# A change to a kernel

A Trainium2 kernel in raw Bass. Each change is traced through the code before it is run; then its result is given, and at the end why.

## The inputs

From the reference program:

~~~python
D_MODEL = 1024
BATCH = 1
SEQ = 256
DEPTH = 1
DEC_BATCH = 8
DEC_SEQ = 1
PAST_LEN = 2048
PAGE_SIZE = 128
N_META = 16
H_A = 4
DK_A = 128
DV_A = 128
D_A_K = H_A * DK_A
D_A_V = H_A * DV_A
H_B = 4
DK_B = 128
DV_B = 128
D_B_K = H_B * DK_B
D_B_V = H_B * DV_B
CONV_W = 4
D_CONV = 2 * D_B_K + D_B_V
CHUNK = 64
D_IN = 2 * D_A_K + 2 * D_A_V + D_CONV + 2 * H_B + D_B_V + 2 * D_MODEL
N_EXPERTS = 32
TOP_K = 4
D_FF = D_MODEL
SWIGLU_LIMIT = 7.0
SWIGLU_ALPHA = 1.702
MOE_BLOCK = 128
RMS_EPS = 1e-6
L2_EPS = 1e-6
kernel_name = "hgrn2_gdn_parallel_moe_step"
~~~

The reference program's inputs, by name, type and shape:

~~~text
x_prompt: float32 [1, 256, 1024]
x_sample: float32 [8, 1, 1024]
state_hgrn: float32 [1, 8, 4, 128, 128]
state_gdn: float32 [1, 8, 4, 128, 128]
state_conv: float32 [1, 8, 3, 1536]
meta_tokens: float32 [16, 1024]
lb_param: float32 [2, 512]
norm_mix: float32 [1, 1024]
w_in: float32 [1, 1024, 6152]
conv_w: float32 [1, 4, 1536]
a_log: float32 [1, 4]
dt_bias: float32 [1, 4]
hgrn_norm_w: float32 [1, 128]
gdn_norm_w: float32 [1, 128]
w_oa: float32 [1, 512, 1024]
w_ob: float32 [1, 512, 1024]
w_out: float32 [1, 1024, 1024]
norm_ffn: float32 [1, 1024]
w_router: float32 [1, 1024, 32]
b_router: float32 [1, 32]
w_gu: float32 [1, 32, 1024, 2048]
b_gu: float32 [1, 32, 2048]
w_down: float32 [1, 32, 1024, 1024]
b_down: float32 [1, 32, 1024]
norm_final: float32 [1024]
~~~

## The kernel

This version passes the check below. Parts that the changes do not touch are left out, as marked.

~~~python
import concourse.bass as bass
from concourse import mybir
from contextlib import ExitStack
F32 = mybir.dt.float32
BF16 = mybir.dt.bfloat16
I32 = mybir.dt.int32
U32 = mybir.dt.uint32
ALU = mybir.AluOpType
ACT = mybir.ActivationFunctionType
AX = mybir.AxisListType
RMS_EPS = 1e-6
L2_EPS = 1e-6
SWIGLU_LIMIT = 7.0
SWIGLU_ALPHA = 1.702
TOP_K = 4
def hybrid_decoder_step(nc, x_prompt, x_sample, state_hgrn, state_gdn, state_conv, meta_tokens, lb_param,
                        norm_mix, w_in, conv_w, a_log, dt_bias, hgrn_norm_w, gdn_norm_w, w_oa, w_ob, w_out,
                        norm_ffn, w_router, b_router, w_gu, b_gu, w_down, b_down, norm_final,
                        y_prompt, y_sample, hgrn_prompt, gdn_prompt, conv_prompt,
                        hgrn_sample, gdn_sample, conv_sample):
    _, SEQ, D = x_prompt.shape
    NS = x_sample.shape[0]
    NM = meta_tokens.shape[0]
    _, _, H, DK, DV = state_hgrn.shape
    CW = conv_w.shape[1]
    DC = state_conv.shape[3]
    NE = w_gu.shape[1]
    KT = D // 128
    FC = DC // 128
    S0 = 8
    SA = S0 + NM
    SE = SA + NS
    T = SE + SEQ
    TN = T - S0
    TQ = T - SA
    TP = 96
    NI = T // TP
    C = 32
    NCC = TP // C
    NCH = T // C
    TURN = [1, 2, 3, 4, 0, 5, 6, 7, 8]
    TURN_B = [1, 2, 3, 4, 5, 6, 7, 0, 8]
    HT = H * T
    CAP = 64
    NBX = NE + (TQ * TOP_K) // CAP
    NBT = NBX + 3
    XB = NBX - NE
    FAR = 8192.0
    SCALE = float(DK) ** -0.5
    HF = D // 2
    AB0 = 4 * H * DK + DC
    WCH = 512
    NCHUNK = (w_in.shape[2] - 2 * H) // WCH
    NRING = 3
    Q_, F_, I_, G_, QB_, KB_, VB_, Z_, GA_, GB_ = 0, 4, 8, 12, 16, 20, 24, 28, 32, 40
    NFT = 48
    ORDER = [4, 5, 6, 0, 1, 2, 3, 7, 8, 9, 10, 11]
    FILL = (33, 34, 35, 36, 37, 38, 39, 40, 41, 42)
    ONE_BANK = 44
    NEARLY = 24
    OA_FILL = ((4, 0), (4, 1), (5, 0), (5, 1), (6, 0), (7, 0), (8, 0), (8, 1))
    LAST_BANKS = ((5, 6), (0, 1), (2, 4))
    X_ROWS = (128, 128, SE)
    X_COL = (SE, SE + 128, 0)
    QUERY = (0, 3, 7, 8, 9, 10, 11)
    ROWS = (128, 128, NS)
    TILES = (2, 0, 1)
    PARTS = (0, 2, 1)
    TOK = (0, 128, 256)
    SMALL = 896
    DOWN0 = 16
    COMB0 = 26
    AHEAD = 4
    GU0 = 16
    ctx = ExitStack()
    with ctx:
        def sb(name, shape, dt=F32):
            return ctx.enter_context(nc.sbuf_tensor(name, shape, dt))
        def sem(name):
            return ctx.enter_context(nc.semaphore(name))
        def dram(name, shape, dt=F32):
            return nc.dram_tensor(name, shape, dt, kind="Internal").ap()
# ... lines 83 to 107 left out
        def wk(at, n, parts=128):
            return work[0:parts, at:at + n]
        def chunk_rows(at):
            return wk(at, NCH * 128).rearrange("p (n d) -> p n d", n=NCH)
        def chunk_blocks(at):
            return wk(at, NCH * C).rearrange("p (n t) -> p n t", n=NCH)
        kdA, vtA, kbe, kdB, vb = (chunk_rows(at) for at in (0, 1152, 3072, 4608, 7296))
        PT, AT, LT, MT, XT = (chunk_blocks(at) for at in (2304, 2592, 8448, 8736, 9024))
        v_new, v_new0 = wk(9312, 128), wk(9440, 128)
        o_sb, v0, sq_out = (wk(5760 + 128 * j, 128) for j in range(3))
        NP = NI * NCC * H
# ... lines 119 to 144 left out
        share = projf[:, 13312:13312 + TQ // 2].bitcast(BF16)
        ident_bf = projf[:, 13456:13520].bitcast(BF16)
        y_parts = [a.bitcast(BF16) for a in (projf[:, 12832:13088], featf[:, 512:768], featf[:, 768:1024])]
        xg = projf[:, 11904:12416]
# ... lines 149 to 154 left out
        x2h = projf[:, 0:NI * D].rearrange("p (i d) -> p i d", i=NI)
        x2_parts = [projf[:, a:a + 1536].bitcast(BF16).rearrange("p (q d) -> p q d", q=3) for a in (3072, 4608, 10368)]
        spA, spB = (wide[:, 2, 512 * j:512 * j + 512].rearrange("p (h v) -> p h v", h=H) for j in range(2))
        cv = [wk(3072 + 1536 * g, HT) for g in range(3)]
# ... lines 159 to 168 left out
        def small(n, dt=F32, parts=128):
            a = sm[0:parts, at[0]:at[0] + n]
            at[0] += n
            assert at[0] <= SMALL
            return a.bitcast(dt) if dt != F32 else a
# ... lines 174 to 191 left out
        def rsmall(n, dt=F32, parts=128):
            a = wr[0:parts, rt[0]:rt[0] + n]
            rt[0] += n
            assert rt[0] <= 3 * HT
            return a.bitcast(dt) if dt != F32 else a
# ... lines 197 to 225 left out
        ps = ctx.enter_context(nc.psum_tensor("ps", [128, 8, 512], F32))
        psf = ps[:].rearrange("p b n -> p (b n)")
        bank = lambda j: ps[:, j, :]
        pair_dram = dram("pair_dram", [NP, C, C])
        inv_dram = dram("inv_dram", [NP, C, C])
        sg = {name: sem(name) for name in """
# ... lines 232 to 245 left out
            woa_in wob_in wout_in wout2_in wout_lo_used merged_ready oab_done mix_done x2_ready
            x2_summed x2_normed x2_high x2_rest x2_mid x2_low x2_turned xTa_ready xTb_ready lg_done sel_made route_in x2_root bias_in nfin_in
            route_consts top_exp rank_done cnt_done
            hot_built rows_picked rows_taken y_rest y_mid y_split hots_built share_turned
# ... lines 250 to 268 left out
        def first_col(n):
            return SA if ORDER[n // 4] in QUERY else S0
        class Steps:
            def __init__(self, eng, name):
                self.eng, self.own, self.count = eng, sg[name], 0
            def __call__(self, ins):
                self.count += 1
                ins.then_inc(self.own, 1)
                self.eng.wait_ge(self.own, self.count)
            def tell(self, ins, name, n=1):
                own, count = mark[name] if name in mark else (sg[name], n)
                ins.then_inc(own, 1)
                self.eng.wait_ge(own, count)
# ... lines 282 to 289 left out
            def win_load(n):
                c = ORDER[n]
                col = WCH * c + (2 * H if WCH * c >= AB0 else 0)
                if n >= NRING:
                    sp.wait_ge(sg["ptile_done"], 4 * (n - NRING + 1))
                src = w_in[0, :, col:col + WCH].rearrange("(k p) n -> p k n", p=128)
                if n:
                    sp.dma_start(win_buf[n % NRING], src).then_inc(sg[f"win_in{n % NRING}"], 16)
                else:
                    sp.dma_start(win_buf[0][:, 0:4], src[:, 0:4]).then_inc(sg["win_half"], 16)
                    sp.dma_start(win_buf[0][:, 4:KT], src[:, 4:KT]).then_inc(sg["win_in0"], 16)
# ... lines 301 to 346 left out
            def gu_rows(e, q):
                src = w_gu[0, e, 256 * q:256 * q + 256, :] if isinstance(e, int) else \
                    w_gu[0][bass.ds(e, 1), 256 * q:256 * q + 256, :].rearrange("a p n -> (a p) n")
                return src.rearrange("(p a) n -> p a n", a=2)
            def spare_load(e, q):
                sp.dma_start(spare[q], gu_rows(e, q)).then_inc(sg[f"spare_in{q}"], 16)
            def gu_load2(e, q):
                sp.dma_start(ring[:, 2 * q:2 * q + 2, :], gu_rows(e, q)).then_inc(w_arrived[2 * q], 16)
            def down_load(e, q):
                src = w_down[0, e, 512 * q:512 * q + 512, :] if isinstance(e, int) else \
                    w_down[0][bass.ds(e, 1), 512 * q:512 * q + 512, :].rearrange("a p n -> (a p) n")
                sp.dma_start(ring[:, KT + 2 * q:KT + 2 * q + 2, :].rearrange("p s (j n) -> p s j n", j=2),
                             src.rearrange("(p s j) n -> p s j n", p=128, s=2)).then_inc(w_arrived[KT + 2 * q], 16)
            def spare_down(e, q):
                src = w_down[0][bass.ds(e, 1), 512 * q:512 * q + 512, :].rearrange("a p n -> (a p) n")
                sp.dma_start(spare[q].rearrange("p s (j n) -> p s j n", j=2),
                             src.rearrange("(p s j) n -> p s j n", p=128, s=2)).then_inc(sg[f"spare_in{q}"], 16)
            def gu_loads(b, e):
                for q in range(KT // 2):
                    sp.wait_ge(sg["gu_used"], GU0 + 8 * b - 8 + 2 * q + 2)
                    sp.dma_start(ring[:, 2 * q:2 * q + 2, :], gu_rows(e, q)) \
                        .then_inc(sg[f"late_in{q}"] if q < 2 else w_arrived[2 * q], 16)
            def down_loads(b, e):
                for q in range(2):
                    sp.wait_ge(sg["down_used"], DOWN0 + 4 * b - 4 + 2 * q + 2)
                    down_load(e, q)
# ... lines 373 to 389 left out
            def behind_pass(b, first, last):
                for q in range(KT // 2):
                    sp.wait_ge(sg["gu_used"], GU0 + 8 * b + 2 * q + 2)
                    if q < 2:
                        first(b + 2, q)
                    else:
                        gu_load2(b + 1, q)
                if last:
                    down_loads(b, b)
# ... lines 399 to 411 left out
            def expert(b):
                return sp.value_load(blke[0:1, bass.ds(b, 1)], min_val=0, max_val=NE - 1)
# ... lines 414 to 433 left out
        def _(pool):
            L = Steps(pool, "pool_step")
            gp = nc.gpsimd
            def masked(out, pattern, base, mult, op=ALU.is_ge, fill=0.0):
                L(gp.affine_select(out=out, in_=out, compare_op=op, fill=fill, base=base, pattern=pattern,
                                   channel_multiplier=mult))
# ... lines 440 to 503 left out
            pool.wait_ge(sg["merged_ready"], KT)
            L(gp.tensor_copy(ident_bf, ident[:]))
            pool.wait_ge(sg["prompt_stored"], 32)
            for a in (rank, gate, lg, selm, m8):
                L(gp.memset(a, 0.0))
            gp.sem_inc(sg["route_consts"], 1)
            def pick(out, b, name):
                gp.tensor_copy(out, eh3[:, bass.ds(b, 1)].to_broadcast([3 * NE, CAP])).then_inc(sg[name], 1)
            pick(sel_gu, 0, "sel_gu_ready")
            pool.wait_ge(sg["rows_picked"], 1)
            for p in (1, 2):
                i = PARTS[p]
                r = ROWS[i]
                pool.wait_ge(sg["x2_high"], p + 1)
                L.tell(gp.tensor_tensor(x2h[0:r, i, :], x2h[0:r, i, :], x2_parts[i][0:r, 0, :], ALU.subtract), "x2_rest", p + 1)
            for p in (1, 2):
                i = PARTS[p]
                r = ROWS[i]
                pool.wait_ge(sg["x2_mid"], p + 1)
                L.tell(gp.tensor_tensor(x2_parts[i][0:r, 2, :], x2h[0:r, i, :], x2_parts[i][0:r, 1, :], ALU.subtract),
                       "x2_low", p + 1)
            pick(sel_dn, 0, "sel_dn_ready")
# ... lines 526 to 544 left out
        def _(pe):
# ... lines 546 to 607 left out
            def project(n0, n1):
                for n in range(n0, n1):
                    project_part(n, 0, KT)
            def turn_tokens(b0, src):
                for n in range(NCH):
                    for h in range(H):
                        last = mm(psf[C * h:C * h + C, 512 * b0 + DV * n:512 * b0 + DV * n + DV],
                                  proj[:, src + h, C * n:C * n + C], ident[:], start=True, stop=True)
                return last
# ... lines 617 to 634 left out
            HP = H * TP
# ... lines 636 to 679 left out
            turn_tokens(3, VB_).then_inc(mark["vB_turned"][0], 1)
            rows = [slice(C * h, C * h + C) for h in range(H)]
            cols = [slice(C * n, C * n + C) for n in range(NCH)]
            def sample_outer(r, keys, v_diag):
                for h in range(H):
                    last = mm(bank(h), keys[rows[h], 0, :], v_diag[rows[h], 512 * r:512 * r + 512], start=True, stop=True)
                return last
            def sample_read(b0):
                for b in range(NS):
                    for h in range(H):
                        last = mm(bank(b0)[rows[h], 0:DV], zq[:, h, b, :], states[:, H * b + h, :],
                                  start=b == 0, stop=b == NS - 1)
                return last
            def stepA_kv(n):
                for h in range(H):
                    last = mm(bank(h)[:, 0:DV], kdA[rows[h], n, :], vtA[rows[h], n, :], start=True, stop=True)
                last.then_inc(sg["stepA_done"], 1)
            def stepA_out(n, j):
                if j:
                    pe.wait_ge(sg["oA_scaled"], j)
                if n:
                    for h in range(H):
                        mm(bank(4)[rows[h], 0:DV], PT[rows[h], n, :], vtA[rows[h], n, :], start=True, stop=False)
                    for h in range(H):
                        last = mm(bank(4)[rows[h], 0:DV], proj[:, I_ + h, cols[n]], spA[:, h, :], start=False, stop=True)
                else:
                    last = sample_read(4)
                last.then_inc(sg["oA_done"], 1)
            def turnA(j):
                pe.wait_ge(sg["oA_scaled"], j + 1)
                if j:
                    pe.wait_ge(sg["gA_done"], j)
                tr(bank(5)[:, 0:128], o_sb, ident[:]).then_inc(sg["oA_turned"], 1)
            project_part(FILL[0], 0, 4)
            pe.wait_ge(*mark["kB_taken"])
            pe.wait_ge(*mark["vB_taken"])
            pe.wait_ge(*mark["stA_diag"])
            pe.wait_ge(*mark["stA_packed"])
            stepA_kv(0)
            project_part(FILL[0], 4, KT)
            for n in range(1, NCH):
                pe.wait_ge(sg["stateA_upd"], H * n)
                if n in (3, 4):
                    pe.wait_ge(sg["stA_added"], H * (n - 2))
                j = TURN.index(n)
                stepA_out(n, j)
                stepA_kv(n)
                if j:
                    turnA(j - 1)
                project_part(FILL[n], 0, 4)
                if n in (2, 3):
                    pe.wait_ge(sg["stateA_upd"], H * (n + 1))
                    sample_outer(n - 2, kdA, v_diag_A).then_inc(sg["stA_outer"], 1)
                project_part(FILL[n], 4, KT)
                if n == 4:
                    stepA_out(0, 4)
                    turnA(3)
            turnA(NCH - 1)
            def out_tile(b, w, g, m):
                for k in range(H):
                    last = mm(bank(b)[:, 0:TQ], w[:, k, 128 * m:128 * m + 128], proj[:, g + k, SA:T], start=k == 0, stop=k == H - 1)
                return last
            project(FILL[9], ONE_BANK)
            pe.wait_ge(sg["stateA_upd"], H * NCH)
            pe.wait_ge(sg["XT_in"], 16 * H)
            for n in range(NCH):
                for h in range(H):
                    last = mm(bank(h)[:, C * n:C * n + C], kbe[rows[h], n, :], XT[rows[h], n, :], start=True, stop=True)
            last.then_inc(mark["wT_done"][0], 1)
            def stepB_start(n):
                for h in range(H):
                    last = mm(bank(5)[rows[h], 0:DV], XT[rows[h], n, :], vb[rows[h], n, :], start=True, stop=n == 0)
                return last
            def attend(n, v):
                for h in range(H):
                    last = mm(bank(4)[rows[h], 0:DV], AT[rows[h], n, :], v[rows[h], :], start=False, stop=True)
                return last
            def turnB(j):
                pe.wait_ge(sg["oB_scaled"], j + 1)
                if j:
                    pe.wait_ge(sg["gB_done"], j)
                if j == 2:
                    pe.wait_ge(*mark["stB_delta"])
                tr(bank(6)[:, 0:128], o_sb, ident[:]).then_inc(sg["oB_turned"], 1)
            def fill(n, second):
                if n < 4:
                    project_part(ONE_BANK + n, 4 * second, 4 * second + 4)
                elif (n, second) in OA_FILL:
                    m = OA_FILL.index((n, second))
                    if m == 0:
                        pe.wait_ge(sg["bank_free"], 4 + NFT)
                        pe.wait_ge(sg["woa_in"], 16)
                    else:
                        pe.wait_ge(sg["oa_gated"], m)
                    out_tile(7, woa_sb, G_, m).then_inc(sg["oa_done"], 1)
            pe.wait_ge(sg["gA_done"], NCH)
            stepB_start(0).then_inc(sg["vnew_done"], 1)
            for n in range(NCH):
                j = TURN_B.index(n) if n else 0
                if n:
                    pe.wait_ge(sg["stateB_upd"], H * n)
                    if n == 1:
                        pe.wait_ge(*mark["wT_taken"])
                        pe.wait_ge(*mark["qdec_ready"])
                    for h in range(H):
                        last = mm(bank(5)[rows[h], 0:DV], wideh(1)[:, h, cols[n]], spB[:, h, :], start=False, stop=True)
                    last.then_inc(sg["vnew_done"], 1)
                    if j:
                        pe.wait_ge(sg["oB_scaled"], j)
                    for h in range(H):
                        mm(bank(4)[rows[h], 0:DV], proj[:, QB_ + h, cols[n]], spB[:, h, :], start=True, stop=False)
                fill(n, 0)
                if n >= 2:
                    turnB(n - 1 if n == 8 else n - 2)
                if n == 0:
                    pe.wait_ge(*mark["wT_taken"])
                if n in (5, 6):
                    pe.wait_ge(sg["stB_added"], H * (n - 4))
                pe.wait_ge(sg["vnew_taken"], n + 1)
                for h in range(H):
                    last = mm(bank(h)[:, 0:DV], kdB[rows[h], n, :], (v_new if n else v_new0)[rows[h], :], start=True, stop=True)
                last.then_inc(sg["kvB_done"], 1)
                if n:
                    attend(n, v_new).then_inc(sg["oB_done"], 1)
                if n + 1 < NCH:
                    stepB_start(n + 1)
                fill(n, 1)
                if n == 3:
                    pe.wait_ge(*mark["stB_decayed"])
                    pe.wait_ge(*mark["stB_packed"])
                    pe.wait_ge(sg["gB_done"], 2)
                    sample_read(6).then_inc(mark["stB_kS"][0], 1)
                if n in (4, 5):
                    pe.wait_ge(sg["stateB_upd"], H * (n + 1))
                    pe.wait_ge(*mark["stB_diag"])
                    sample_outer(n - 4, kdB, v_diag_B).then_inc(sg["stB_outer"], 1)
                if n == 7:
                    turnB(6)
                    pe.wait_ge(sg["oB_scaled"], 7)
                    sample_read(4).then_inc(sg["oB_done"], 1)
            turnB(NCH - 1)
            pe.wait_ge(sg["stateB_upd"], H * NCH)
            pe.wait_ge(sg["gB_done"], NCH)
            pe.wait_ge(sg["wob_in"], 16)
            for m in range(KT):
                if m == KT - 1:
                    pe.wait_ge(sg["oa_gated"], KT)
                out_tile(m, wob_sb, Z_, m).then_inc(sg["oab_done"], 1)
            pe.wait_ge(sg["merged_ready"], 4)
            pe.wait_ge(sg["wout_in"], 16)
            def w_mix(k, d0, n):
                return (wout_lo[:, k, :] if k < 4 else wout_hi[:, k - 4, :])[:, d0:d0 + n]
            def mix(i, j, k0, k1):
                for k in range(k0, k1):
                    last = mm(bank(4 * i + j), feat[:, k, SE + 128 * i:SE + 128 * i + 128], w_mix(k, 512 * j, 512),
                              start=k == 0, stop=k == KT - 1)
                if k1 == KT:
                    last.then_inc(sg["mix_done"], 1)
            def mix_samples(k0, k1):
                for k in range(k0, k1):
                    for g in range(4):
                        last = mm(bank(3)[C * g:C * g + NS, 0:256], feat[:, k, SA:SE], w_mix(k, 256 * g, 256),
                                  start=k == 0, stop=k == KT - 1)
                return last
            def turn_x2(i, j):
                pe.wait_ge(sg["x2_ready"], 2 * i + j + 2)
                for k in range(4 * j, 4 * j + 4):
                    last = tr(bank((6, 0)[i] + j)[:, 128 * (k % 4):128 * (k % 4) + 128],
                              x_tok[:, i, 128 * k:128 * k + 128], ident[:])
                last.then_inc(sg["x2_turned"], 1)
            def turn_samples():
                pe.wait_ge(sg["x2_ready"], 1)
                for k in range(KT):
                    last = tr(bank(2)[:, NS * k:NS * k + NS], x_tok[0:NS, 2, 128 * k:128 * k + 128], ident[0:NS, 0:NS])
                last.then_inc(sg["x2_turned"], 1)
            LOGIT_BANK = (6, 0, 2)
            def logits(p, k0=0, k1=KT):
                i = TILES[p]
                r = ROWS[i]
                if p == 0:
                    pe.wait_ge(*mark["w_rt_ready"])
                for k in range(k0, k1):
                    if k == 0:
                        pe.wait_ge(sg["xTa_ready"], p + 1)
                    if k == 4 and p:
                        pe.wait_ge(sg["xTb_ready"], p)
                    last = mm(bank(LOGIT_BANK[i])[0:r, 0:NE], xnT[:, k, TOK[i]:TOK[i] + r], w_rt[:, k, :],
                              start=k == 0, stop=k == KT - 1)
                if k1 == KT:
                    last.then_inc(sg["lg_done"], 1)
            def count_ranks(p):
                pe.wait_ge(sg["sel_made"], p + 1)
                i = TILES[p]
                r = ROWS[i]
                out = bank(7)[0:r, NE * i:NE * i + NE]
                last = mm(out, triT[0:r, 0:r], selm[0:r, i, :], start=True, stop=p == 0)
                for o in range(p):
                    ro = ROWS[TILES[o]]
                    last = mm(out, ones[0:ro, 0:r], selm[0:ro, TILES[o], :], start=False, stop=o == p - 1)
                last.then_inc(sg["rank_done"], 1)
            for j in range(2):
                mix(0, j, 0, 4)
            pe.wait_ge(sg["merged_ready"], KT)
            for j in range(2):
                mix(1, j, 0, 4)
            mix_samples(0, 4).then_inc(sg["wout_lo_used"], 1)
            pe.wait_ge(sg["wout2_in"], 16)
            mix_samples(4, KT).then_inc(sg["mix_done"], 1)
            mix(0, 0, 4, KT)
            turn_samples()
            mix(0, 1, 4, KT)
            logits(0)
            mix(1, 0, 4, KT)
            for j in range(2):
                turn_x2(0, j)
            mix(1, 1, 4, 6)
            turn_x2(1, 0)
            logits(1)
            mix(1, 1, 6, KT)
            pe.wait_ge(sg["route_consts"], 2)
            count_ranks(0)
            count_ranks(1)
            turn_x2(1, 1)
            logits(2)
            pe.wait_ge(sg["hot_built"], 1)
            for q, name in enumerate(("x2_high", "x2_mid", "x2_low")):
                pe.wait_ge(sg[name], 1)
                for j in range(2):
                    mm(bank(2)[64 * j:64 * j + 64, :], hot[:, 0, :], x2_parts[0][:, q, 512 * j:512 * j + 512],
                       start=q == 0, stop=False)
            for j in range(2):
                mm(bank(2)[64 * j:64 * j + 64, :], hot_smp, x2h[0:NS, 2, 512 * j:512 * j + 512], start=False, stop=False)
            count_ranks(2)
            for i in range(NI):
                r = ROWS[i]
                last = mm(bank(4)[:, 0:NE], ones[0:r, :], selm[0:r, i, :], start=i == 0, stop=i == NI - 1)
            last.then_inc(sg["cnt_done"], 1)
            turned = bank(2).rearrange("p (c n) -> p c n", c=4)
            hid_T = bank(3).rearrange("p (c t) -> p c t", c=4)
            def pick_rows(b):
                pe.wait_ge(sg["hot_built"], b + 2)
                for q, name in enumerate(("x2_high", "x2_mid", "x2_low")):
                    pe.wait_ge(sg[name], NI)
                    for i in range(NI):
                        for j in range(2):
                            r = ROWS[i]
                            last = mm(bank(2)[64 * j:64 * j + 64, :], hot[0:r, i, :], x2_parts[i][0:r, q, 512 * j:512 * j + 512],
                                      start=q == 0 and i == 0, stop=q == 2 and i == NI - 1)
                last.then_inc(sg["rows_picked"], 1)
            def turn_rows(b):
                pe.wait_ge(sg["rows_taken"], b + 1)
                pe.sem_inc(sg["wait_passed"], 1)
                for c in range(4):
                    last = tr(turned[:, c, :], xg[:, 256 * (c // 2) + c % 2:256 * (c // 2) + 256:2], ident[:])
                last.then_inc(sg["xg_turned"], 1)
            def turn_share(b):
                pe.wait_ge(sg["hots_built"], AHEAD + b + 1)
                for i in range(NI):
                    r = ROWS[i]
                    mm(bank(7)[:, TOK[i]:TOK[i] + r], hots[0:r, i, :], ident_bf[0:r, 0:r], start=True, stop=True)
                for i in range(NI):
                    r = ROWS[i]
                    last = mm(bank(7)[:, TQ:TQ + 3], hots[0:r, i, :], gate_b[0:r, i, :], start=i == 0, stop=i == NI - 1)
                last.then_inc(sg["share_turned"], 1)
            def combine(taken, i):
                pe.wait_ge(sg["comb_taken"], taken + 2 * i)
                if i == 2:
                    pe.sem_inc(sg["wait_passed"], 1)
                for q in range(3):
                    for j in range(2):
                        r = ROWS[i]
                        last = mm(bank(5 + j)[0:r, :], share[64 * j:64 * j + 64, TOK[i]:TOK[i] + r],
                                  y_parts[q][64 * j:64 * j + 64, :], start=q == 0, stop=q == 2)
                last.then_inc(sg["comb_done"], 1)
            def combine_last(taken, i):
                if taken is not None:
                    pe.wait_ge(sg["comb_taken"], taken)
                for j in range(2):
                    r = ROWS[i]
                    last = mm(bank(LAST_BANKS[i][j])[0:r, :], share_last[64 * j:64 * j + 64, TOK[i]:TOK[i] + r],
                              y_out[64 * j:64 * j + 64, :], start=True, stop=True)
                last.then_inc(sg["comb_done"], 1)
            def turn_hid(b):
                pe.wait_ge(sg["hid_ready"], AHEAD + b + 1)
                pe.sem_inc(sg["wait_passed"], 1)
                for c in range(4):
                    last = tr(hid_T[:, c, :], hid[:, c::4], ident[:])
                last.then_inc(sg["hid_turned"], 1)
            def gate_up(b, count01, spared=False, late=False, turn=False, share_of=None, next_rows=True, add_of=None):
                pe.wait_ge(sg["sel_gu_ready"], b + 1)
                pe.wait_ge(sg["up_clipped"], b + 1)
                for j in range(4):
                    mm(bank(j // 2)[64 * (j % 2):64 * (j % 2) + 64, :], sel_gu, b3[:, 512 * j:512 * j + 512],
                       start=True, stop=False)
                pe.wait_ge(sg["xg_ready"], b + 1)
                for k in range(KT):
                    if k % 2 == 0:
                        if k < 4 and spared:
                            pe.wait_ge(sg[f"spare_in{k // 2}"], count01)
                        else:
                            pe.wait_ge(w_arrived[k], count01 if k < 4 else 16 * (b + 1))
                            if k < 4 and late:
                                pe.wait_ge(sg[f"late_in{k // 2}"], 16 * (b + 1))
                    w = spare[k // 2][:, k % 2, :] if k < 4 and spared else ring[:, k, :]
                    for j in range(4):
                        last = mm(bank(j // 2)[64 * (j % 2):64 * (j % 2) + 64, :], xgT[:, k % 4, k // 4, :],
                                  w[:, 512 * j:512 * j + 512], start=False, stop=k == KT - 1)
                    last.then_inc(sg["gu_used"], 1)
                    if share_of is not None and k == 1:
                        turn_share(share_of)
                    if turn and k == 3:
                        turn_hid(b - 1)
                    if next_rows and k == 5:
                        pick_rows(b + 1)
                    if add_of is not None and k >= 5:
                        if k == 5:
                            pe.wait_ge(sg["y_split"], AHEAD + add_of + 1)
                        combine(6 * add_of + COMB0, k - 5)
            def down(b, add_at=(0, 2, 4), turns=False, h=hidT, spared=False, y=4):
                pe.wait_ge(sg["sel_dn_ready"], AHEAD + b + 1)
                if y == 4:
                    pe.wait_ge(sg["y_ready"], AHEAD + b + 1)
                for j in range(2):
                    mm(bank(y)[64 * j:64 * j + 64, :], sel_dn, b3[:, 2048 + 512 * j:2560 + 512 * j], start=True, stop=False)
                pe.wait_ge(sg["hidT_ready"], AHEAD + b + 1)
                for k in range(KT):
                    w = spare[k // 4][:, k // 2 % 2, :] if spared else ring[:, KT + k // 2, :]
                    if k % 4 == 0:
                        if spared:
                            pe.wait_ge(sg[f"spare_in{k // 4}"], 8 * NE)
                        else:
                            pe.wait_ge(w_arrived[KT + k // 2], 16 * b + 32)
                    for j in range(2):
                        n = (k % 2) * 1024 + 512 * j
                        last = mm(bank(y)[64 * j:64 * j + 64, :], h[:, k % 4, 64 * (k // 4):64 * (k // 4) + 64],
                                  w[:, n:n + 512], start=False, stop=k == KT - 1)
                    if k % 2:
                        last.then_inc(sg["down_used"], 1)
                    if k in add_at:
                        if k == add_at[0]:
                            pe.wait_ge(sg["y_split"], AHEAD + b)
                        combine(6 * b + COMB0 - 6, add_at.index(k))
                    if turns and k == 1:
                        turn_share(b)
                    if turns and k == 5:
                        turn_hid(b + 1)
            for name in ("share_turned", "hid_turned"):
                pe.sem_inc(sg[name], AHEAD)
            pe.sem_inc(sg["gu_used"], GU0)
            pe.sem_inc(sg["down_used"], DOWN0)
            pe.sem_inc(sg["comb_taken"], COMB0)
            pe.wait_ge(sg["hot_built"], 2)
            pe.wait_ge(sg["x2_normed"], NI)
            for j in range(2):
                last = mm(bank(2)[64 * j:64 * j + 64, :], hot_f32, x2h[:, 1, 512 * j:512 * j + 512], start=False, stop=True)
            last.then_inc(sg["rows_picked"], 1)
            turn_rows(0)
            gate_up(0, 16)
            turn_rows(1)
            gate_up(1, 16, spared=True, turn=True)
            turn_rows(2)
            down(0, ())
            pe.wait_ge(*mark["nb_ready"])
            nb = pe.value_load(nbi[0:1, 0:1], min_val=NE, max_val=NBX)
            with pe.Fori(1, NE - 3, 2) as b:
                gate_up(b + 1, 8 * b + 40, turn=True, share_of=b - 1)
                turn_rows(b + 2)
                down(b)
                gate_up(b + 2, 8 * b + 24, spared=True, turn=True, share_of=b)
                turn_rows(b + 3)
                down(b + 1)
            with pe.Fori(NE - 3, nb - 2) as b:
                gate_up(b + 1, 8 * NE + 16, late=True, turn=True, share_of=b - 1)
                turn_rows(b + 2)
                down(b)
            gate_up(nb - 1, 8 * NE + 16, late=True, turn=True, share_of=nb - 3, next_rows=False, add_of=nb - 3)
            down(nb - 2, (), turns=True)
            turn_share(nb - 1)
            down(nb - 1, (3, 4, 5), h=hidT_last, spared=True, y=2)
            pe.wait_ge(sg["share_ready"], AHEAD + nb + 1)
            pe.wait_ge(sg["y_ready"], AHEAD + nb + 1)
            for i in range(NI):
                combine_last(None if i else 6 * nb + COMB0 - 6, i)
        @block.scalar
        def _(act):
            L = Steps(act, "act_step")
            f = nc.scalar.activation
            act.dma_start(prm_rows[0:KT, :], norm_mix.rearrange("l (k p) -> (l k) p", p=128)).then_inc(sg["prm_in"], 16)
            act.dma_start(prm_rows[8:16, :], lb_param.rearrange("r (h p) -> (r h) p", p=128)).then_inc(sg["prm_in"], 16)
            act.dma_start(prm_rows[16:64, :], conv_w.rearrange("l j (f p) -> (l j f) p", p=128)).then_inc(sg["prm_in"], 16)
            act.dma_start(prm_rows[64:65, :], hgrn_norm_w).then_inc(sg["prm_in"], 16)
            act.dma_start(prm_rows[65:66, :], gdn_norm_w).then_inc(sg["prm_in"], 16)
            act.dma_start(prm_rows[66:74, :], norm_ffn.rearrange("l (k p) -> (l k) p", p=128)).then_inc(sg["prm_in"], 16)
            act.dma_start(alb, a_log.to_broadcast([TP, H])).then_inc(sg["par_in"], 16)
            act.dma_start(dtb, dt_bias.to_broadcast([TP, H])).then_inc(sg["par_in"], 16)
            act.wait_ge(*mark["eps_ready"])
            L(f(smx[:, 0, 0:1], epsb[:, 0:1], ACT.Sqrt))
            for i in range(NI):
                r = X_ROWS[i]
                act.wait_ge(sg[f"x_in{i}"], 16 if i < 2 else 48)
                L(f(xh[0:r, i, :], x_tok[0:r, i, :], ACT.Square, accum_out=ss[0:r, i:i + 1]))
                L.tell(f(rstd[0:r, i:i + 1], ss[0:r, i:i + 1], ACT.Sqrt, scale=1.0 / D, bias=epsb[0:r, 0:1]), "x_summed", i + 1)
            act.wait_ge(*mark["prm_ready"])
            for i in range(NI):
                r, c0 = X_ROWS[i], X_COL[i]
                act.wait_ge(sg["x_turned"], 2 * i + 2)
                for k in range(4, KT):
                    last = f(feat[:, k, c0:c0 + r], bank(3 + 2 * i)[:, r * (k - 4):r * (k - 4) + r], ACT.Copy,
                             scale=prmT[:, k:k + 1])
                last.then_inc(sg["feat_rest"], 1)
            act.dma_start(conv_sample[0, :, 0:CW - 2, :], state_conv[0, :, 1:CW - 1, :]).then_inc(sg["conv_stored"], 16)
            act.wait_ge(sg["par_in"], 32)
            L(f(alb, alb, ACT.Exp))
            act.wait_ge(*mark["lb_diff"])
            L(f(lbt, lbt, ACT.Exp))
            L.tell(f(omlb, omlb, ACT.Exp), "lb_exp")
            group = lambda g: proj[:, g:g + H, :]
            cvh = lambda g: cv[g].rearrange("p (h t) -> p h t", h=H)
            def conv_sigmoid(g):
                act.wait_ge(sg["conv_out"], g + 1)
                L.tell(f(group(QB_ + H * g), cvh(g), ACT.Sigmoid), "conv_sig", g + 1)
            def tile_bank(n):
                return 4 + n % 4 if n < NEARLY else 6 + n % 2 if n < ONE_BANK else 7
            def take_tiles(n0, n1):
                for n in range(n0, n1):
                    act.wait_ge(sg["ptile_done"], n + 1)
                    c0 = first_col(n)
                    f(proj[:, 4 * ORDER[n // 4] + n % 4, c0:T], bank(tile_bank(n))[:, 0:T - c0], ACT.Copy) \
                        .then_inc(sg["bank_free"], 1)
            take_tiles(0, 4)
            act.wait_ge(*mark["g_pre"])
            L(f(Gl, Gl, ACT.Exp))
            L.tell(f(Gl, Gl, ACT.Ln, bias=1.0), "g_exp")
            L.tell(f(bt, ab[:, :, H:2 * H], ACT.Sigmoid), "beta_sig")
            with act.Fori(1, FC // 4) as it:
                for m in range(4):
                    act.wait_ge(sg["ptile_done"], 4 * it + m + 1)
                    f(proj[:, bass.ds(4 * it + (QB_ + m), 1), S0:T], bank(4 + m)[:, 0:TN].rearrange("p (a t) -> p a t", a=1),
                      ACT.Copy).then_inc(sg["bank_free"], 1)
            take_tiles(12, 16)
            conv_sigmoid(0)
            act.wait_ge(sg["bank_free"], 4 + 16)
            L.tell(f(wideh(0), group(Q_), ACT.Sigmoid), "a_sig", 1)
            take_tiles(16, 20)
            conv_sigmoid(1)
            act.wait_ge(sg["bank_free"], 4 + 20)
            L.tell(f(wideh(1), group(F_), ACT.Sigmoid), "a_sig", 2)
            L.tell(f(wideh(2), group(F_), ACT.Sigmoid, scale=-1.0), "a_sig", 3)
            take_tiles(20, 24)
            conv_sigmoid(2)
            for g in range(2):
                act.wait_ge(sg["conv_done"], g + 1)
                L.tell(f(cvh(g), group(QB_ + H * g), ACT.Square), "sq_ready", g + 1)
            take_tiles(24, 26)
            by_chunk = lambda a: a.rearrange("p (n d) -> p n d", n=NCH)
            act.wait_ge(*mark["vA_turned"])
            act.wait_ge(sg["x_turned"], 2 * NI)
            L.tell(f(vtA, by_chunk(psf[:, 0:NCH * DV]), ACT.Copy), "vA_taken", 1)
            act.wait_ge(*mark["a_fg"])
            L.tell(f(group(F_), wideh(1), ACT.Ln), "a_ln")
            take_tiles(26, 28)
            for g in range(2):
                act.wait_ge(sg["l2_done"], g + 1)
                L.tell(f(cv[g], psf[:, 1536 * (1 - g):1536 * (1 - g) + HT], ACT.Ln, bias=epsb[:, 0:1]), "l2_log", g + 1)
            for g in range(2):
                L.tell(f(cv[g], cv[g], ACT.Exp, scale=-0.5), "l2_root", g + 1)
            act.wait_ge(*mark["a_diff"])
            L.tell(f(wideh(0), group(F_), ACT.Exp), "a_exp", 1)
            L.tell(f(group(F_), group(F_), ACT.Exp, scale=-1.0), "a_exp", 2)
            L.tell(f(group(I_), wideh(1), ACT.Exp), "a_expb")
            act.wait_ge(*mark["bcast_done"])
            act.wait_ge(sg["conv_done"], 3)
            L.tell(f(cv[2].rearrange("p (h i t) -> p i h t", h=H, i=NI),
                     ps[:, 0:NI, 0:H * TP].rearrange("p i (h t) -> p i h t", h=H), ACT.Exp), "G_exps", 1)
            L.tell(f(sbeg, bank(0)[:, H * TP:H * TP + H * NS].rearrange("p (h b) -> p h b", h=H), ACT.Exp), "G_exps", 2)
            act.wait_ge(*mark["conv_turned"])
            L.tell(f(conv_new, bank(3)[:, 0:3 * 128], ACT.Copy), "conv_rows")
            take_tiles(28, 30)
            act.wait_ge(*mark["lt_diff"])
            L.tell(f(LT, LT, ACT.Exp), "lt_exp", 1)
            L.tell(f(bG, Gs, ACT.Exp), "lt_exp", 2)
            L.tell(f(eGl, eGl, ACT.Exp), "lt_exp", 3)
            act.wait_ge(*mark["a_kdiff"])
            L.tell(f(group(Q_), group(Q_), ACT.Exp), "a_kexp")
            take_tiles(30, 32)
            act.wait_ge(*mark["kA_turned"])
            L.tell(f(kdA, by_chunk(psf[:, 1536:1536 + NCH * DK]), ACT.Copy), "kA_taken", 1)
            act.wait_ge(*mark["scA_done"])
            act.wait_ge(sg["bank_free"], 4 + NEARLY + 8)
            L.tell(f(group(F_), group(G_), ACT.Sigmoid), "n_sig", 1)
            L.tell(f(wideh(1), group(Z_), ACT.Sigmoid), "n_sig", 2)
            for g in range(4):
                cols = slice(384 * g, 384 * g + 384)
                act.dma_start(conv_sample[0, :, CW - 2, cols], conv_new[C * g:C * g + NS, :]).then_inc(sg["conv_stored"], 16)
                act.dma_start(conv_prompt[0, 0, :, cols], conv_new[C * g + NS:C * g + NS + 3, :]).then_inc(sg["conv_stored"], 16)
            take_tiles(32, FILL[1])
            def root_A(j):
                act.wait_ge(sg["oA_done"], j + 1)
                L(f(sq_out, bank(4)[:, 0:DV], ACT.Square, scale=float(DV) ** -0.5, accum_out=ssA[:, j:j + 1]))
                L.tell(f(ssA[:, j:j + 1], ssA[:, j:j + 1], ACT.Sqrt, bias=epsb[:, 0:1]), "oA_root", j + 1)
            for n in range(1, NCH):
                root_A(TURN.index(n))
                take_tiles(FILL[n], FILL[n + 1])
                if n == 4:
                    root_A(4)
            take_tiles(FILL[9], ONE_BANK)
            L.tell(f(proj[:, GA_:GB_, :], proj[:, GA_:GB_, :], ACT.Sigmoid), "gates_sig", 1)
            act.wait_ge(*mark["wT_done"])
            act.wait_ge(sg["silu_done"], 2)
            L.tell(f(wideh(1), ps[:, 0:H, 0:T], ACT.Copy, scale=-1.0), "wT_taken")
            def root_B(j):
                act.wait_ge(sg["oB_done"], j + 1)
                L(f(sq_out, bank(4)[:, 0:DV], ACT.Square, scale=float(DV) ** -0.5, accum_out=ssB[:, j:j + 1]))
                L.tell(f(ssB[:, j:j + 1], ssB[:, j:j + 1], ACT.Sqrt, bias=epsb[:, 0:1]), "oB_root", j + 1)
            for n in range(NCH):
                act.wait_ge(sg["vnew_done"], n + 1)
                L.tell(f(v_new if n else v_new0, bank(5)[:, 0:DV], ACT.Copy), "vnew_taken", n + 1)
                if n:
                    root_B(TURN_B.index(n))
                if n < 4:
                    take_tiles(ONE_BANK + n, ONE_BANK + n + 1)
                if n == 7:
                    root_B(7)
                    act.dma_start(gdn_sample[0].rearrange("b h k v -> k (b h) v"), states[:]).then_inc(sg["stB_stored"], 16)
            act.wait_ge(sg["bank_free"], 4 + NFT)
            L.tell(f(proj[:, GB_:NFT, :], proj[:, GB_:NFT, :], ACT.Sigmoid), "gates_sig", 2)
            act.wait_ge(sg["bias_in"], 96)
            for q in range(3):
                if q:
                    act.wait_ge(sg["b3_less"], q)
                L.tell(f(b3, b_f32, ACT.Copy), "b3_ready", q + 1)
            def square_sum(p):
                i = TILES[p]
                r = ROWS[i]
                act.wait_ge(sg["x2_ready"], 2 * p + 1)
                L(f(x2h[0:r, i, :], x_tok[0:r, i, :], ACT.Square, accum_out=ss[0:r, i:i + 1]))
                L.tell(f(rstd[0:r, i:i + 1], ss[0:r, i:i + 1], ACT.Sqrt, scale=1.0 / D, bias=epsb[0:r, 0:1]), "x2_summed", p + 1)
            def take_xT(p):
                i = TILES[p]
                act.wait_ge(sg["x2_turned"], 2 * p if p else 1)
                if p:
                    ins = f(xnT[:, 0:4, TOK[i]:TOK[i] + 128], bank((6, 0)[i]).rearrange("p (k t) -> p k t", k=4), ACT.Copy)
                else:
                    ins = f(xnT[:, :, TOK[i]:TOK[i] + NS], bank(2)[:, 0:KT * NS].rearrange("p (k t) -> p k t", k=KT), ACT.Copy)
                L.tell(ins, "xTa_ready", p + 1)
            def normed(p):
                i = TILES[p]
                r = ROWS[i]
                act.wait_ge(sg["x2_root"], p + 1)
                L.tell(f(x2h[0:r, i, :], x_tok[0:r, i, :], ACT.Copy, scale=rstd[0:r, i:i + 1]), "x2_normed", p + 1)
            def high(p):
                i = PARTS[p]
                r = ROWS[i]
                L.tell(f(x2_parts[i][0:r, 0, :], x2h[0:r, i, :], ACT.Copy), "x2_high", p + 1)
            def middle(p):
                i = PARTS[p]
                r = ROWS[i]
                act.wait_ge(sg["x2_rest"], p + 1)
                L.tell(f(x2_parts[i][0:r, 1, :], x2h[0:r, i, :], ACT.Copy), "x2_mid", p + 1)
            square_sum(0)
            take_xT(0)
# ... lines 1241 to 1251 left out
            def take_rows(b):
                act.wait_ge(sg["rows_picked"], b + 1)
                f(xg, bank(2), ACT.Copy).then_inc(sg["rows_taken"], 1)
            def sigmoid(b):
                act.wait_ge(sg["gate_clipped"], AHEAD + b + 1)
                f(hid_s, hid_g, ACT.Sigmoid, scale=SWIGLU_ALPHA).then_inc(sg["sig_ready"], 1)
            def take_hidT(b, out=hidT):
                act.wait_ge(sg["hid_turned"], AHEAD + b + 1)
                f(out, bank(3).rearrange("p (c t) -> p c t", c=4), ACT.Copy).then_inc(sg["hidT_ready"], 1)
# ... lines 1261 to 1312 left out
        def _(dve):
            L = Steps(dve, "dve_step")
# ... lines 1315 to 1408 left out
            NN = HT // C
# ... lines 1410 to 1478 left out
            def add_outer(r, outer, added):
                dve.wait_ge(sg[outer], r + 1)
                for h in range(H):
                    st = st4[:, 4 * r:4 * r + 4, h, :]
                    tt(st, st, bank(h).rearrange("p (b v) -> p b v", b=4), ALU.add).then_inc(sg[added], 1)
            def update(S, dec, h, n, done):
                if n == 0:
                    v.tensor_copy(S[:, h, :], bank(h)[:, 0:DV]).then_inc(sg[done], 1)
                else:
                    stt(out=S[:, h, :], in0=S[:, h, :], scalar=dec[:, h, n:n + 1], in1=bank(h)[:, 0:DV],
                        op0=ALU.mult, op1=ALU.add).then_inc(sg[done], 1)
            def update_A(n):
                dve.wait_ge(sg["stepA_done"], n + 1)
                if n:
                    dve.wait_ge(sg["stateA_upd"], H * n)
                for h in range(H):
                    update(spA, decA, h, n, "stateA_upd")
            def scale_A(j):
                dve.wait_ge(sg["oA_root"], j + 1)
                if j:
                    dve.wait_ge(sg["oA_turned"], j)
                L(v.reciprocal(ssA[:, j:j + 1], ssA[:, j:j + 1]))
                L.tell(ts(o_sb, bank(4)[:, 0:DV], ssA[:, j:j + 1], None, ALU.mult), "oA_scaled", j + 1)
            def gate_A(j):
                if j == 0:
                    dve.wait_ge(sg["silu_done"], 1)
                dve.wait_ge(sg["oA_turned"], j + 1)
                y = proj[:, G_:G_ + H, C * TURN[j]:C * TURN[j] + C]
                L.tell(stt(out=y, in0=bank(5)[:, 0:H * C].rearrange("p (h t) -> p h t", h=H), scalar=prmT[:, 64:65], in1=y,
                           op0=ALU.mult, op1=ALU.mult), "gA_done", j + 1)
            def slot_A(n):
                j = TURN.index(n)
                update_A(n)
                scale_A(j)
                if j:
                    gate_A(j - 1)
# ... lines 1515 to 1545 left out
            def update_B(n):
                dve.wait_ge(sg["kvB_done"], n + 1)
                if n:
                    dve.wait_ge(sg["stateB_upd"], H * n)
                for h in range(H):
                    update(spB, decB, h, n, "stateB_upd")
            def scale_B(j):
                dve.wait_ge(sg["oB_root"], j + 1)
                if j:
                    dve.wait_ge(sg["oB_turned"], j)
                L(v.reciprocal(ssB[:, j:j + 1], ssB[:, j:j + 1]))
                L.tell(ts(o_sb, bank(4)[:, 0:DV], ssB[:, j:j + 1], None, ALU.mult), "oB_scaled", j + 1)
            def gate_B(j):
                if j == 0:
                    dve.wait_ge(sg["silu_done"], 2)
                dve.wait_ge(sg["oB_turned"], j + 1)
                y = proj[:, Z_:Z_ + H, C * TURN_B[j]:C * TURN_B[j] + C]
                L.tell(stt(out=y, in0=bank(6)[:, 0:H * C].rearrange("p (h t) -> p h t", h=H), scalar=prmT[:, 65:66], in1=y,
                           op0=ALU.mult, op1=ALU.mult), "gB_done", j + 1)
            def gate_oa(m):
                if m == 0:
                    dve.wait_ge(sg["gates_sig"], 1)
                dve.wait_ge(sg["oa_done"], m + 1)
                tt(proj[:, GA_ + m, SA:T], bank(7)[:, 0:TQ], proj[:, GA_ + m, SA:T], ALU.mult).then_inc(sg["oa_gated"], 1)
# ... lines 1570 to 1595 left out
            def less(i):
                dve.wait_ge(sg["b3_ready"], i + 1)
                L.tell(stt(out=b_f32, in0=b3, scalar=lower[:, i:i + 1], in1=b_f32, op0=ALU.mult, op1=ALU.add),
                       "b3_less", i + 1)
# ... lines 1600 to 1608 left out
            def add_mix(i, j):
                dve.wait_ge(sg["mix_done"], 2 * i + j + 2)
                x = x_tok[:, i, 512 * j:512 * j + 512]
                L.tell(tt(x, x, bank(4 * i + j), ALU.add), "x2_ready", 2 * i + j + 2)
            def add_samples():
                dve.wait_ge(sg["mix_done"], 1)
                for g in range(4):
                    x = x_tok[0:NS, 2, 256 * g:256 * g + 256]
                    ins = tt(x, x, bank(3)[C * g:C * g + NS, 0:256], ALU.add)
                    L.tell(ins, "x2_ready", 1) if g == 3 else L(ins)
            def root(p):
                i = TILES[p]
                dve.wait_ge(sg["x2_summed"], p + 1)
                L.tell(v.reciprocal(rstd[0:ROWS[i], i:i + 1], rstd[0:ROWS[i], i:i + 1]), "x2_root", p + 1)
            def take_xT(p):
                i = TILES[p]
                dve.wait_ge(sg["x2_turned"], 2 * p + 1)
                L.tell(v.tensor_copy(xnT[:, 4:8, TOK[i]:TOK[i] + 128],
                                     bank((7, 1)[i]).rearrange("p (k t) -> p k t", k=4)), "xTb_ready", p)
# ... lines 1628 to 1640 left out
            def rest_of_first():
                dve.wait_ge(sg["x2_high"], 1)
                L.tell(tt(x2h[:, 0, :], x2h[:, 0, :], x2_parts[0][:, 0, :], ALU.subtract), "x2_rest", 1)
            def place(p):
                i = TILES[p]
                r = ROWS[i]
                dve.wait_ge(sg["rank_done"], max(p + 1, 2))
                L(tt(rank[0:r, i, 0:NE], bank(7)[0:r, NE * i:NE * i + NE], selb[0:r, i], ALU.add))
                out = (hot_smp, hot[:, 0, :], hot_f32)[p]
                ins = tt(out, iota_s[0:r, 0:CAP], rank[0:r, i, 0:1].to_broadcast([r, CAP]), ALU.is_equal)
                if p:
                    ins.then_inc(sg["hot_built"], 1)
# ... lines 1653 to 1663 left out
            dve.wait_ge(sg["x2_mid"], 1)
            L.tell(tt(x2_parts[0][:, 2, :], x2h[:, 0, :], x2_parts[0][:, 1, :], ALU.subtract), "x2_low", 1)
            select(1)
            add_mix(1, 1)
# ... lines 1668 to 1673 left out
            def build_hot(b):
                tt(hot, iota_s[:, 0:CAP].rearrange("p (o s) -> p o s", o=1).to_broadcast([128, NI, CAP]),
                   rank[:, :, bass.ds(b, 1)].to_broadcast([128, NI, CAP]), ALU.is_equal).then_inc(sg["hot_built"], 1)
            def build_hots(b):
                tt(hots, iota_s.rearrange("p (o s) -> p o s", o=1).to_broadcast([128, NI, 128]),
                   rank[:, :, bass.ds(b, 1)].to_broadcast([128, NI, 128]), ALU.is_equal)
                v.tensor_copy(gate_b.rearrange("p i (o q) -> p i o q", o=1), gate3[:, :, bass.ds(b, 1), :]) \
                    .then_inc(sg["hots_built"], 1)
# ... lines 1682 to 1716 left out
            def take_share(b, out=share, g=gs):
                dve.wait_ge(sg["share_turned"], AHEAD + b + 1)
                v.tensor_copy(out, bank(7)[:, 0:TQ])
                v.tensor_reduce(g, bank(7)[:, TQ:TQ + 3], AX.X, ALU.add).then_inc(sg["share_ready"], 1)
            def split_y(b):
                dve.wait_ge(sg["y_ready"], AHEAD + b + 2)
                tt(y_out, y_out, y_parts[0], ALU.subtract).then_inc(sg["y_rest"], 1)
                dve.wait_ge(sg["y_mid"], AHEAD + b + 1)
                tt(y_parts[2], y_out, y_parts[1], ALU.subtract).then_inc(sg["y_split"], 1)
            def after_rows(b):
                dve.wait_ge(sg["rows_picked"], b)
                build_hot(b)
            def add_back(done, banks=((5, 6),) * NI):
                for i in range(NI):
                    dve.wait_ge(sg["comb_done"], done + i + 1)
                    for j in range(2):
                        r = ROWS[i]
                        x = x_tok[0:r, i, 512 * j:512 * j + 512]
                        tt(x, x, bank(banks[i][j])[0:r, :], ALU.add).then_inc(sg["comb_taken"], 1)
# ... lines 1736 to 1800 left out
_INS = ["x_prompt", "x_sample", "state_hgrn", "state_gdn", "state_conv", "meta_tokens", "lb_param", "norm_mix",
        "w_in", "conv_w", "a_log", "dt_bias", "hgrn_norm_w", "gdn_norm_w", "w_oa", "w_ob", "w_out", "norm_ffn",
        "w_router", "b_router", "w_gu", "b_gu", "w_down", "b_down", "norm_final"]
def kernel(**inputs):
# ... lines 1805 to 1810 left out
    for name in _INS:
        a = _np.ascontiguousarray(inputs[name])
        arrays[f"in_{name}"] = a
        args.append(nc.dram_tensor(f"in_{name}", a.shape, _mybir.dt.from_np(a.dtype), kind="ExternalInput").ap())
# ... lines 1815 to 1821 left out
    for i, s in enumerate(outs):
        args.append(nc.dram_tensor(f"out_{i}", tuple(s), _mybir.dt.float32, kind="ExternalOutput").ap())
# ... lines 1824 to 1827 left out
~~~

## The check

Each version is built for the chip and then run in the instruction-level simulator with its race detector on. The run must end, and the outputs must be finite and agree with the reference within bounds. A version can fail by a data race, a semaphore race, a deadlock, NaN or inf, wrong values, a read of memory that it has not written, or a refusal by the build. The simulator fills memory that was never written with NaN and refuses most reads of bytes that still belong to an earlier tile. The race detector takes semaphore waits and drains, with what follows from them, as order. Queue order serves between TensorE's matmuls and transposes, except in the row-tile case below; on another engine it does not order a compute instruction's write after an earlier compute instruction's read, whatever the distance. It also counts as data races, when nothing orders them, two engines on one PSUM bank and 32-partition quadrant, reads included; two matmuls from different row tiles of one tiling mode into one bank and quadrant; and two Pool instructions in which different Q7 cores both read or both write the same 16 partitions, the cores being counted from each operand's start partition. A wait on an engine's compute instruction covers its earlier compute instructions. Most reads of SBUF or PSUM bytes last written under another tensor's name are refused, padding included.

## Change 1, to the kernel above

~~~diff
--- before.py
+++ after.py
@@ -877,6 +877,9 @@
                     ro = ROWS[TILES[o]]
                     last = mm(out, ones[0:ro, 0:r], selm[0:ro, TILES[o], :], start=False, stop=o == p - 1)
                 last.then_inc(sg["rank_done"], 1)
+            def keep_warm(n):
+                for _ in range(n):
+                    mm(bank(5), ident_bf, x2_parts[0][:, 0, 0:512], start=True, stop=True)
             for j in range(2):
                 mix(0, j, 0, 4)
             pe.wait_ge(sg["merged_ready"], KT)
@@ -899,8 +902,11 @@
             pe.wait_ge(sg["route_consts"], 2)
             count_ranks(0)
             count_ranks(1)
+            keep_warm(2)
             turn_x2(1, 1)
-            logits(2)
+            logits(2, 0, 4)
+            keep_warm(3)
+            logits(2, 4, KT)
             pe.wait_ge(sg["hot_built"], 1)
             for q, name in enumerate(("x2_high", "x2_mid", "x2_low")):
                 pe.wait_ge(sg[name], 1)
@@ -914,6 +920,7 @@
                 r = ROWS[i]
                 last = mm(bank(4)[:, 0:NE], ones[0:r, :], selm[0:r, i, :], start=i == 0, stop=i == NI - 1)
             last.then_inc(sg["cnt_done"], 1)
+            keep_warm(2)
             turned = bank(2).rearrange("p (c n) -> p c n", c=4)
             hid_T = bank(3).rearrange("p (c t) -> p c t", c=4)
             def pick_rows(b):
@@ -1033,6 +1040,7 @@
             for j in range(2):
                 last = mm(bank(2)[64 * j:64 * j + 64, :], hot_f32, x2h[:, 1, 512 * j:512 * j + 512], start=False, stop=True)
             last.then_inc(sg["rows_picked"], 1)
+            keep_warm(3)
             turn_rows(0)
             gate_up(0, 16)
             turn_rows(1)
~~~

### Trace

1. The hunks, in order.
 - Hunk 1 defines `keep_warm(n)`: n matmuls of `ident_bf` (stationary) against `x2_parts[0][:, 0, 0:512]` (moving), into all of `bank(5)`, with `start=True, stop=True`, no wait and no increment.
 - Hunk 2 puts `keep_warm(2)` between `count_ranks(1)` and `turn_x2(1, 1)`, and splits `logits(2)` into k 0..3 and k 4..7 with `keep_warm(3)` between.
 - Hunk 3 puts `keep_warm(2)` after the `cnt_done` increment.
 - Hunk 4 puts `keep_warm(3)` between the `rows_picked` increment and `turn_rows(0)`.

2. Are the operands legal? Both are bf16 in SBUF. `ident_bf` is `projf[:, 13456:13520]`, 64 fp32 columns, so 128 bf16 columns. The moving operand has 512 columns. The output is 128 by 512 fp32, which is 2 KiB: exactly one bank, the limit the Trainium skill's PSUM page gives for one matmul. The body of `mm` is left out; the same kinds of operand are passed to it elsewhere. Nothing here is refused.

3. Is `ident_bf` written before the first `keep_warm`? Pool runs `L(gp.tensor_copy(ident_bf, ident[:]))`, waits for it, and only later runs `gp.sem_inc(sg["route_consts"], 1)`. PE has passed `pe.wait_ge(sg["route_consts"], 2)` before `count_ranks(0)`. The other increment is on a line left out; if these two are the only ones, the value 2 includes this one. This closes on that wait.

4. Is `x2_parts[0][:, 0]` written by then? PE's own wait on `x2_high` comes only after the first two calls. `high(0)` writes those bytes under this name and signals `x2_high` = 1. On DVE, `rest_of_first` waits for that, `middle(0)` on ACT needs `x2_rest` = 1, and DVE waits `dve.wait_ge(sg["x2_mid"], 1)` before `select(1)`. `count_ranks(1)` waits `sel_made` >= 2. The body of `select` is left out, but its call for p = 1 is the natural source of that second count, and it stands after the `x2_mid` wait. So the read is ordered through the chain. The part stays live for `pick_rows` as well.

5. What does bank 5 hold at the first call? `mix(i, j, ...)` writes `bank(4 * i + j)`, so `mix(1, 1, 4, 6)` and `mix(1, 1, 6, KT)` accumulate into bank 5. The last one increments `mix_done` to 5: samples 1, then (0,0), (0,1), (1,0), (1,1). Its reader is `add_mix(1, 1)`: `dve.wait_ge(sg["mix_done"], 5)`, then `tt(x, x, bank(4 * i + j), ALU.add)` signalling `x2_ready` = 5.

6. Does anything make the first `keep_warm(2)` wait for that read? PE order is `mix(1, 1, 6, KT)`, `route_consts` >= 2, `count_ranks(0)` with `sel_made` >= 1, `count_ranks(1)` with `sel_made` >= 2, `keep_warm(2)`, and then `turn_x2(1, 1)`, whose first line waits `x2_ready` >= 2*1 + 1 + 2 = 5. That wait would cover the read, but it stands after the new matmuls. DVE order is `select(1)`, then `add_mix(1, 1)`. So `sel_made` = 2 from `select(1)` says nothing about the add behind it. `route_consts` is awaited earlier still and cannot help through Pool's increment. The suspicion holds: the write to bank 5 with `start=True` and DVE's read of bank 5 share all four quadrants with no order. If PE wins, the residual tile 1, columns 512..1023, receives a product of the identity and a normalised part instead of the mix. The PSUM page also counts the overlapping access as a bank collision.

7. The `logits` split: the first part covers k = 0..3 with `xTa_ready` >= 3; the second starts at k = 4 and waits `xTb_ready` >= 2. `start` falls only at k = 0, and `stop` and `lg_done` only at k = 7. The interleaved matmuls use bank 5 while the logits use `LOGIT_BANK[1]` = 0, so the bits of bank 0 are not cleared. This is sound, and `turn_x2(1, 1)` has already waited for the add.

8. The later calls: after `cnt_done` and after `rows_picked`, bank 5's add is over. The open group in bank 2 and the count in bank 4 are other banks. The next user of bank 5 is `combine`, which starts with `start=q == 0` on the same TensorE queue, where matmuls complete in program order. No fault here.

9. Forecast: one fault, in the first inserted call. The overwrite of bank 5 and the read in `add_mix(1, 1)` are unordered on any schedule, so the race detector should report this ahead of any comparison of values; wrong residuals would be the second symptom.

Verdict before the run: it fails with a data race (chance of passing: 4 in 100).

### Result

The version failed with a data race.

~~~text
PsumBankConflict: PSUM bank conflict (core 0): DVE READ(ps) and the earlier PE WRITE(ps) both use PSUM bank 5, partitions 0-31, and nothing orders them: the earlier instruction is PE instruction #1293 and engine DVE is only synchronized with PE instructions through #1288.
Prior Instruction I-2200 :  PE Matmult out=[dt.float32@ps_set+2560:[[4096, 128], [1, 512]]] in=[dt.bfloat16@proj_set+6144:[[27648, 128], [1, 512]], dt.bfloat16@proj_set+26912:[[27648, 128], [1, 128]]] start_tensor_calc=True stop_tensor_calc=True tile_size=(128, 128) tile_position=(0, 0) 
Current Instruction I-4667 : DVE TensorTensor wait:S[mix_done]>=5 out=[dt.float32@x_tok_set+1536:[[3072, 128], [1, 512]]] in=[dt.float32@x_tok_set+1536:[[3072, 128], [1, 512]], dt.float32@ps_set+2560:[[4096, 128], [1, 512]]] op=AluOpType.add  update:S[x2_ready]++1
~~~

## Trying a fix

Step 6 found this: `ps_set+2560` is 5 * 512, bank 5, written by the first `keep_warm(2)` while `add_mix(1, 1)` waits only `mix_done` >= 5. Bank 4 suits this call: `turn_x2(1, 0)` has already waited `x2_ready` >= 4, which covers its last reader, `add_mix(1, 0)`.

~~~diff
--- before.py
+++ after.py
@@ -878,7 +878,7 @@
                     last = mm(out, ones[0:ro, 0:r], selm[0:ro, TILES[o], :], start=False, stop=o == p - 1)
                 last.then_inc(sg["rank_done"], 1)
-            def keep_warm(n):
+            def keep_warm(n, b=5):
                 for _ in range(n):
-                    mm(bank(5), ident_bf, x2_parts[0][:, 0, 0:512], start=True, stop=True)
+                    mm(bank(b), ident_bf, x2_parts[0][:, 0, 0:512], start=True, stop=True)
             for j in range(2):
                 mix(0, j, 0, 4)
@@ -903,5 +903,5 @@
             count_ranks(0)
             count_ranks(1)
-            keep_warm(2)
+            keep_warm(2, 4)
             turn_x2(1, 1)
             logits(2, 0, 4)
~~~

The early matmuls leave bank 5 to the pending add and stay ahead of the `x2_ready` >= 5 wait. Bank 4 is next written by the full-row count matmul with `start` set, in TensorE queue order. The later calls keep bank 5, after that wait. No count or space changes. The remaining risk is an order of `x2_high` before `sel_made` that rests on left-out DVE lines, and a left-out use of bank 4; both look unlikely. Chance of passing: 93 in 100.

The patched version passed the check.

The run confirms that the reported conflict is gone and that nothing else stops the version as patched; it was not run on a chip. The patch cures the fault without a new wait and keeps all ten inserted matmuls and the `logits(2)` split. That no use of bank 4 in the left-out lines conflicts with the moved call was a guess, which the pass bears out. Moving the call below the first line of `turn_x2(1, 1)` would also serve, but it would give up the early slot.

## Why change 1 failed

The deciding rule is in the Trainium skill's PSUM page: two engines may not use one bank and quadrant at once, so an order must hold between them. Before the change nothing wrote bank 5 between its last mix and the wait that opens `turn_x2(1, 1)`; that wait protected the bank's next user.

A chip could be harmed too, if the accesses overlap or the write comes first: the page reports PSUM_COLLISION with wrong read data, and an early overwrite loses the mix. Not run on a chip.

The trace in hindsight. Step 6 decided it, by setting the PE order beside the DVE order; the count of 5 in step 5 holds as well.

Steps 3 and 4 rested on left-out lines: the other increment of `route_consts`, and where `select` signals `sel_made`. The failing run reported nothing against either operand. The patched version adds no wait on `x2_high`, so it still rests on step 4's chain, and its pass is compatible with both steps. Steps 7 and 8 agree with the pass too: the split and the later calls on bank 5 remain. No second fault was named.

To carry over. When filler matmuls are put into a PSUM bank, find the last reader of that bank's earlier result and check that a wait covering that read stands before the filler on the PE queue, not merely a wait on something the reader's engine did earlier.
